# A change to a kernel

A Trainium2 kernel in raw Bass. Each change is traced through the code before it is run; then its result is given, and at the end why.

## The inputs

From the reference program:

~~~python
D_MODEL = 1024
BATCH = 1
SEQ = 128
DEPTH = 2
DEC_BATCH = 1
DEC_SEQ = 512
PAST_LEN = 128
GRID_W = 64
N_ATT_LAYERS = (DEPTH + 1) // 2
N_SSD_LAYERS = DEPTH // 2
EPS = 1e-6
MIX_W = D_MODEL
DA_HEADS = 4
DA_HD = 64
DA_QK_W = DA_HEADS * 2 * DA_HD
DA_V_W = DA_HEADS * 2 * DA_HD
POOL_W = MIX_W - DA_V_W
POOL_WINDOWS = (2, 4, 8, 16)
POOL_GROUPS = 4
POOL_GC = POOL_W // POOL_GROUPS
ATT_IN_W = 2 * DA_QK_W + DA_V_W + POOL_W
Q_BLOCK = 128
ROPE_THETA = 10000.0
ROPE_NF = DA_HD // 4
SSD_DI = 2 * D_MODEL
SSD_HEADDIM = 64
SSD_HEADS = SSD_DI // SSD_HEADDIM
SSD_GROUPS = 4
SSD_STATE = 128
SSD_CONV = 3
SSD_CHUNK = 128
SSD_XBC_W = SSD_DI + 2 * SSD_GROUPS * SSD_STATE
SSD_IN_W = SSD_DI + SSD_XBC_W + 2 * SSD_HEADS
D_FF = 2816
FFN_CONV = 3
kernel_name = "hybrid_diffusion_diffattn_pool_ssd_step"
~~~

The reference program's inputs, by name, type and shape:

~~~text
x_prompt: float32 [1, 128, 1024]
x_sample: float32 [1, 512, 1024]
cache_k: float32 [1, 1, 128, 4, 2, 64]
cache_v: float32 [1, 1, 128, 4, 128]
state_ssm_fwd: float32 [1, 1, 32, 64, 128]
state_ssm_bwd: float32 [1, 1, 32, 64, 128]
c: float32 [1, 1024]
c_ctx: float32 [1024]
ada_w: float32 [2, 1024, 6144]
ada_b: float32 [2, 6144]
norm_mix_g: float32 [2, 1024]
norm_ffn_g: float32 [2, 1024]
att_w_in: float32 [1, 1024, 2048]
att_lambda: float32 [1, 4, 64]
att_subln_g: float32 [1, 128]
pool_w: float32 [1, 4, 128, 128]
pool_scale: float32 [1, 512]
att_w_out: float32 [1, 1024, 1024]
ssd_w_in: float32 [1, 1024, 5184]
ssd_conv_w: float32 [1, 3, 3072]
ssd_conv_b: float32 [1, 3072]
ssd_dt_bias: float32 [1, 2, 32]
ssd_a_log: float32 [1, 2, 32]
ssd_d: float32 [1, 32]
ssd_norm_g: float32 [1, 2048]
ssd_w_out: float32 [1, 2048, 1024]
ffn_w_up: float32 [2, 1024, 5632]
ffn_conv_w: float32 [2, 3, 5632]
ffn_conv_b: float32 [2, 5632]
ffn_w_down: float32 [2, 2816, 1024]
final_norm_g: float32 [1024]
~~~

## The kernel

This version passes the check below. Parts that the changes do not touch are left out, as marked.

~~~python
import math
from contextlib import ExitStack
import numpy as np
import concourse.bass as bass
from concourse import mybir
F32 = mybir.dt.float32
F32R = mybir.dt.float32r
ALU = mybir.AluOpType
ACT = mybir.ActivationFunctionType
AXX = mybir.AxisListType.X
P = 128
D = 1024
KD = D // P
NP_, NS = 128, 512
W = NP_ + 1 + NS + 1
# ... lines 16 to 22 left out
FF = 2816
# ... lines 24 to 27 left out
GH = 8
# ... lines 29 to 35 left out
T_F1 = T_O + 16
# ... lines 37 to 42 stand in the diff
              ("ada_b", 96), ("ssd_norm_g", 16), ("ssd_conv_w", 72), ("ssd_conv_b", 24), ("ffn_conv_w", 264),
              ("ffn_conv_b", 88))
PARAM_AT = {}
# ... lines 46 to 53 left out
    after = {}
# ... lines 55 to 108 left out
def ssd_schedule():
    after = {}
    def put(e, q, *ev):
        after.setdefault((e, q), []).append(ev)
    for g in range(GROUPS):
# ... lines 114 to 122 left out
        for c in range(CHUNKS):
            at = (3, 6, 10, 13, 16)[c]
# ... lines 125 to 153 left out
class Steps:
    def __init__(self, eng, sem):
        self.eng, self.sem, self.n, self.off = eng, sem, 0, 0
    def __call__(self, instruction):
        instruction.then_inc(self.sem, 1)
        self.n += 1
    def wait(self):
        self.eng.wait_ge(self.sem, self.off + self.n)
    def turn(self, i, per):
        self.mark, self.per, self.off = self.n, per, i * per
    def leave(self, turns):
        assert self.n - self.mark == self.per, (self.n - self.mark, self.per)
        self.n, self.off = self.mark + turns * self.per, 0
def bc(ap, at, n):
    shape = list(ap.shape)
    return ap.unsqueeze(at).broadcast_to(shape[:at] + [n] + shape[at:])
def build(nc, A, O):
    with ExitStack() as ctx:
        base = -(-nc.sbuf_base // 32) * 32
        top = [base]
        def at(name, shape, dt, offset):
            t = nc.alloc_sbuf_tensor_at(name, shape, dt, offset=offset)
            return t, offset + -(-4 * int(np.prod(shape[1:])) // 32) * 32
# ... lines 177 to 183 stand in the diff
                assert here[0] <= end, (name, here[0])
                return t
            return alloc
# ... lines 187 to 190 left out
        pmat = fixed("pmat", [P, 4, P])
        wdt_hi = fixed("wdt_hi", [P, KD, 64], F32R)
# ... lines 193 to 200 stand in the diff
        dtb_bc = fixed("dtb_bc", [P, 64])
        a_bc = fixed("a_bc", [P, 64])
        d_bc = fixed("d_bc", [P, 32])
# ... lines 204 to 206 left out
        y_hi, _ = at("y_hi", [P, 2 * KD, W], F32R, h_at)
        g_at = top[0]
        g_hi = fixed("g_hi", [P, KD, W], F32R)
        g_lo = fixed("g_lo", [P, KD, W], F32R)
# ... lines 211 to 221 stand in the diff
        a = phase(rest_at)
        sq = [a(f"sq{i}", [P, W]) for i in range(2)]
        diag = a("diag", [P, CHUNKS, P])
# ... lines 225 to 231 stand in the diff
        for _i in range(2):
            a(f"_padt{_i}", [P, W])
        x_in = a("x_in", [P, CHUNKS, D])
# ... lines 235 to 240 stand in the diff
        fg_bc = a("fg_bc", [P, D])
        y_out = [a(f"y_out{i}", [P, D]) for i in range(2)]
        a = phase(x_at)
        rope = a("rope", [P, 2, NS])
        inv_n = a("inv_n", [P, NP_ + NS])
# ... lines 246 to 293 left out
        def bank(b, n=512, o=0):
            return ps[:, 512 * b + o:512 * b + o + n]
        def sem(name):
# ... lines 297 to 303 stand in the diff
            "x_spilled", "x_back", "rope_in", "ck_dma", "cv_dma0", "cv_dma1"))
        inv_in = sem("inv_in")
        k_stored, v_stored, acs_stored, st_in_dma, st_stored, fg_in = (sem(n) for n in (
            "k_stored", "v_stored", "acs_stored", "st_in_dma", "st_stored", "fg_in"))
        R_in, R_used = [sem("R_in0"), sem("R_in1")], sem("R_used")
        w_hi_done, w_split, mm_done = sem("w_hi_done"), sem("w_split"), sem("mm_done")
        acc_free_dve, acc_free_act = sem("acc_free_dve"), sem("acc_free_act")
        dve_step, act_step = sem("dve_step"), sem("act_step")
# ... lines 312 to 318 stand in the diff
        qkv_raw, q_roped, k_roped, v_done, smax, pexp, att_a = (sem(n) for n in (
            "qkv_raw", "q_roped", "k_roped", "v_done", "smax", "pexp", "att_a"))
        aT_done, o_copied, o_sqd, o_ms, o_root, o_dg, o_n, o_hi, pool_in, pool_y, pool_hi, g_ready = (sem(n) for n in (
            "aT_done", "o_copied", "o_sqd", "o_ms", "o_root", "o_dg", "o_n", "o_hi", "pool_in", "pool_y", "pool_hi",
            "mix_ready"))
        ffn_id, ffn_silu, hm_done, ffn_hi, f_ready = (sem(n) for n in ("ffn_id", "ffn_silu", "hm_done", "ffn_hi",
                                                                       "ffn_ready"))
        dt_mm, dt_xb, dt_exp, da_done, acs_mm, acs_done, tot_w, acs_exp, wst_done, acsT_ps, acsT_done = (
            sem(n) for n in ("dt_mm", "dt_xb", "dt_exp", "da_done", "acs_mm", "acs_done", "tot_w", "acs_exp",
                             "wst_done", "acsT_ps", "acsT_done"))
        ssd_mm, ssd_free_act, ssd_free_dve = sem("ssd_mm"), sem("ssd_free_act"), sem("ssd_free_dve")
        conv_id, conv_silu, zs_done, tok_done, xw_done, st_done, seg_done, seg_exp, cbm_done, W_done, y_done = (
            sem(n) for n in ("conv_id", "conv_silu", "zs_done", "tok_done", "xw_done", "st_done", "seg_done",
                             "seg_exp", "cbm_done", "W_done", "y_done"))
        st_copied, yg_done = sem("st_copied"), sem("yg_done")
        yn_hi, y_ready, y_sqd, y_ss, yr_ms, yr_root, yr_dg, yr_rb, yr_done = (sem(n) for n in (
            "yn_hi", "y_ready", "y_sqd", "y_ss", "yr_ms", "yr_root", "yr_dg", "yr_rb", "yr_done"))
        fin_ps, fin_y, so_x, da_read, pmat_in = sem("fin_ps"), sem("fin_y"), sem("so_x"), sem("da_read"), sem("pmat_in")
        y_stored = [sem("y_stored0"), sem("y_stored1")]
# ... lines 338 to 373 left out
        w_ao = A["att_w_out"][0].rearrange(kp, p=P)
        w_ssd = A["ssd_w_in"][0].rearrange(kp, p=P)
        w_so = A["ssd_w_out"][0].rearrange(kp, p=P)
# ... lines 377 to 383 stand in the diff
                n = 0
                srcs = {
                    "c_ctx": A["c_ctx"].rearrange("(r c) -> r c", c=P), "c": A["c"].rearrange("o (r c) -> (o r) c", c=P),
# ... lines 387 to 406 left out
            def ada(s):
                l, c0 = divmod(s * 256, 6 * D)
                src = w_ada[l][:, :, c0:c0 + 256]
                if s < 8:
                    if s >= 5:
# ... lines 412 to 420 stand in the diff
            def load(slot, t, src, k=KD):
# ... lines 422 to 427 stand in the diff
                src = A["x_prompt"][0] if c == 0 else A["x_sample"][0, (c - 1) * P:c * P, :]
# ... lines 429 to 431 left out
            sp.dma_start(lam_in[:, :, :], A["att_lambda"][0].partition_broadcast(P)).then_inc(bcast_in, 16)
# ... lines 433 to 436 left out
            sp.dma_start(d_bc[:, :], A["ssd_d"][0].partition_broadcast(P)).then_inc(bcast_in, 16)
            sp.dma_start(pmat[:, :, :], A["pool_w"][0].rearrange("g c d -> c g d")).then_inc(pmat_in, 16)
# ... lines 439 to 447 stand in the diff
            sp.dma_start(rope[:, :, :], A["tables"][:, 4 * P:4 * P + 2 * NS].rearrange("p (a b) -> p a b", a=2)
                         ).then_inc(rope_in, 16)
            sp.dma_start(ck_in[:, :, :], A["cache_k"][0, 0].rearrange("t h c d -> t h (c d)")).then_inc(ck_dma, 16)
            sp.dma_start(inv_n[:, :], A["inv_n"][0].partition_broadcast(P)).then_inc(inv_in, 16)
            for h in range(2):
# ... lines 453 to 460 stand in the diff
                    sp.dma_start(O["new_cache_v"][0, 0, :, h, :], v_tok[h % 2][:, 0, :]).then_inc(v_stored, 16)
# ... lines 462 to 464 left out
                if t in (9, 12):
                    h = 2 + (t - 9) // 3
                    sp.wait_ge(*att_end(("PV", h - 2, 4)))
                    sp.dma_start(v_tok[h % 2][:, CHUNKS, :], A["cache_v"][0, 0, :, h, :]
# ... lines 469 to 476 stand in the diff
                    sp.wait_ge(*att_end(("trk", 3)))
                    sp.dma_start(O["new_cache_k"][0, 0, :, 3, :, :].rearrange("t c d -> t (c d)"), k_out[:, :]
                                 ).then_inc(k_stored, 16)
                if t > 16:
                    sp.wait_ge(pool_y, t - 16)
                    sp.dma_start(inv_n[:, :], A["inv_n"][t - 16].partition_broadcast(P)).then_inc(inv_in, 16)
            sp.wait_ge(g_ready, 8)
# ... lines 484 to 494 stand in the diff
                    def two_pairs(i):
                        for j in range(2):
# ... lines 497 to 527 stand in the diff
            def row_loads(n, d_):
# ... lines 529 to 541 left out
            def state_stores(g):
                for d_, name in enumerate(("new_state_fwd", "new_state_bwd")):
                    dst = O[name][0, 0, g * GH:(g + 1) * GH].rearrange("(q r) p n -> (r p) q n", r=2)
                    sp.wait_ge(*ssd_end(("stT", g, d_)))
                    sp.dma_start(dst, st_out[:, :, :]).then_inc(st_stored, 16)
# ... lines 547 to 584 left out
            for c in range(CHUNKS):
                dst = O["y_prompt"][0] if c == 0 else O["y_sample"][0, (c - 1) * P:c * P, :]
# ... lines 587 to 594 left out
        def _(pool):
            nc.gpsimd.memset(ones[:, :], 1.0).then_inc(ones_done, 1)
            def split(j, t, i, k):
# ... lines 598 to 607 left out
                nc.gpsimd.tensor_tensor(w_lo[j % 2][:, 0:k, :], raw[j][:, 0:k, :], w_hi[j % 2][:, 0:k, :].bitcast(F32),
                                        ALU.subtract).then_inc(w_split, 1)
# ... lines 610 to 618 left out
        def _(pe):
            mm, tr = nc.tensor.matmul, nc.tensor.transpose
# ... lines 621 to 630 left out
            def begin(t, a_):
                pe.wait_ge(w_split, t + 1)
                if isinstance(a_, int):
                    if a_ >= 2:
# ... lines 635 to 653 stand in the diff
                    ins = mm(bank(7, 1, c), buf[:, chunk_col(c):chunk_col(c) + P], ones[:, 0:1],
                             start=isinstance(m, int) and m == 0 and c == 0,
                             stop=isinstance(m, int) and m == 7 and c == CHUNKS - 1, skip_group_check=True)
                ins.then_inc(ss_done, 1)
            def rb(src, pair=4):
                mm(bank(pair, P), ones[:, :], src[:, 0, :], start=True, stop=True)
                return mm(bank(pair + 1), ones[:, :], src[:, 1:CHUNKS, :], start=True, stop=True)
# ... lines 661 to 673 stand in the diff
            for k in range(KD):
# ... lines 675 to 682 left out
                    ss(0, k - 1, sq[(k - 1) % 2])
# ... lines 684 to 697 stand in the diff
                if kind == "mm":
                    _, t, q = ev
# ... lines 700 to 702 left out
                        pe.wait_ge(x_spilled, 16)
# ... lines 704 to 711 stand in the diff
# ... lines 712 to 743 left out
                elif kind == "T":
                    _, h, j = ev
# ... lines 746 to 750 left out
                elif kind == "PV":
                    _, h, j = ev
# ... lines 753 to 779 left out
            def out_tile(m, slot, t, n, ready=None):
                begin(t, m + A_B if isinstance(m, int) else None)
                steps(t, slot, slot, g_hi, g_lo, range(KD), ready=ready).then_inc(mm_done, 1)
            def mix_wait(k):
# ... lines 784 to 803 stand in the diff
                            pe.wait_ge(acc_free_dve, dve_accs(ap) + 2 * i + half - 2)
# ... lines 805 to 817 stand in the diff
# ... lines 818 to 820 left out
                            ready = (lambda k: pe.wait_ge(f_ready, FT * l + m0 + k + 1)) if peeled and half == 0 else None
# ... lines 822 to 854 left out
            for ev in SSD:
                kind = ev[0]
                if kind == "mm":
                    _, e, q = ev
# ... lines 859 to 1006 left out
        def _(act):
# ... lines 1008 to 1011 left out
# ... lines 1012 to 1017 stand in the diff
                act.wait_ge(xt_ps, k + 1)
                b = 4 if k % 2 == 0 else 2
                A_(xT[:, k, 0:NP_], bank(b, P), ACT.Copy)
                A_(xT[:, k, S0:S0 + NS], bank(b + 1), ACT.Copy).then_inc(xt_done, 1)
# ... lines 1022 to 1025 left out
            def norm(n):
# ... lines 1027 to 1029 left out
                for k in range(KD):
                    act.wait_ge(t_done, 8 * n + k + 1)
# ... lines 1032 to 1037 stand in the diff
            act.wait_ge(bcast_in, 64)
# ... lines 1039 to 1044 left out
            for ev in ATT:
                kind = ev[0]
                if kind == "mm":
                    _, t, q = ev
                    if q == 3 and t < 12:
# ... lines 1050 to 1059 left out
                        A_((q_raw, k_raw, v_raw)[i][:, :], acc(t % 2), ACT.Copy).then_inc(acc_free_act, 1)
# ... lines 1061 to 1074 left out
                elif kind == "S":
                    _, h, j = ev
# ... lines 1077 to 1086 left out
                elif kind == "T":
                    _, h, j = ev
# ... lines 1089 to 1091 left out
                elif kind == "PV":
                    _, h, j = ev
# ... lines 1094 to 1096 left out
                    col = chunk_col(j)
                    A_(o_sb[:, col:col + P], bank(b, P), ACT.Copy).then_inc(att_free_act, 1)
# ... lines 1099 to 1105 left out
                elif kind == "rbO":
                    h = ev[1]
                    act.wait_ge(*att_end(ev))
                    A_(g_hi[:, h, :], o_nrm[:, :], ACT.Copy).then_inc(o_hi, 1)
                elif kind == "pool":
                    g = ev[1]
                    act.wait_ge(*att_end(ev))
                    A_(g_hi[:, 4 + g, :], pmul[:, :], ACT.Copy).then_inc(pool_hi, 1)
            def square(n, m, free, buf):
                act.wait_ge(*free)
                act.wait_ge(ss_done, m + (8 * n - 1))
                A_(buf[:, :], xT_at(m), ACT.Square).then_inc(sq_ready, 1)
            def xT_at(m):
# ... lines 1119 to 1124 stand in the diff
                return par[:, bass.ds(row, 1)] if not isinstance(row, int) else par[:, row:row + 1]
            def ffn(l, t0, a0):
                wc, bcol = PARAM_AT["ffn_conv_w"] + l * 132, PARAM_AT["ffn_conv_b"] + l * 44
                n_ = 2 * l + 1
# ... lines 1129 to 1136 stand in the diff
                                if isinstance(i, int) and f0 == 0:
                                    pass
                                else:
                                    act.wait_ge(ffn_silu, i + f0)
                            elif not (isinstance(i, int) and f0 == 0):
                                act.wait_ge(hm_done, i + f0)
                            A_(buf[:, :], acc(half), ACT.Identity, bias=taps_of("", m + bcol),
                               scale=taps_of("", m + (wc + 44))).then_inc(ffn_id, 1)
                        act.wait_ge(acc_free_dve, 2 * i + dve_accs(ap))
                        A_(sg[:, :], cg[:, :], ACT.Silu).then_inc(ffn_silu, 1)
# ... lines 1147 to 1155 stand in the diff
                            for half in range(2):
# ... lines 1157 to 1173 left out
            A_(acsT[:, 0:512], ps[0:64, 512 * 6:512 * 7], ACT.Copy).then_inc(acsT_done, 1)
            A_(acsT[:, 512:640], ps[0:64, 512 * 7:512 * 7 + P], ACT.Copy).then_inc(acsT_done, 1)
# ... lines 1176 to 1183 left out
            for ev in SSD:
                kind = ev[0]
                if kind == "mm":
                    _, e, q = ev
# ... lines 1188 to 1201 left out
                    buf = conv_buf(e)
# ... lines 1203 to 1208 left out
                if kind in ("trB", "trx"):
                    for i in range(2):
                        b = ssd_wait(ev + (i,))
                        cs = slice(1, CHUNKS) if i == 0 else slice(0, 1)
                        dst = b_tok[g % 2][:, cs, :] if kind == "trB" else \
# ... lines 1214 to 1265 left out
        def _(dve):
            tt, ts, stt, cp = nc.vector.tensor_tensor, nc.vector.tensor_scalar, nc.vector.scalar_tensor_tensor, \
# ... lines 1268 to 1280 left out
            dve.wait_ge(par_ps, 1)
# ... lines 1282 to 1294 stand in the diff
                name = "norm_mix_g" if n % 2 == 0 else "norm_ffn_g"
# ... lines 1296 to 1298 left out
            def inv_root(n):
                dve.wait_ge(ss_done, 8 * n + 8)
                ts(small[:, 0:5], bank(7, 5), 1.0 / D, EPS, ALU.mult, ALU.add).then_inc(ms_done, 1)
# ... lines 1302 to 1304 left out
            def norm(n):
                inv_root(n)
                tt(diag[:, :, :], bc(ident, 1, CHUNKS), bc(small[:, 48:53], 2, P), ALU.mult).then_inc(diag_done, 1)
# ... lines 1308 to 1315 left out
                for k in range(KD):
# ... lines 1317 to 1322 left out
                        (step(ins) if s_ == 0 else ins.then_inc(t_done, 1))
# ... lines 1324 to 1332 stand in the diff
            step.wait()
# ... lines 1334 to 1340 stand in the diff
            norm(0)
# ... lines 1342 to 1361 left out
            for ev in ATT:
                kind = ev[0]
                if kind == "mm":
# ... lines 1365 to 1372 stand in the diff
                        src = acc(t % 2)
# ... lines 1374 to 1376 left out
                        cp(pb[0][:, 152:152 + NS], src[:, S0:S0 + NS]).then_inc(acc_free_dve, 1)
                        dve.wait_ge(acc_free_dve, dve_accs(t))
                        s_, lo_ = pb[0], 0
                        for d_ in range(g + 1):
# ... lines 1381 to 1383 left out
                            dst = pb[1 + d_ % 2]
# ... lines 1385 to 1387 left out
                            s_, lo_ = dst, nlo
# ... lines 1389 to 1424 left out
                elif kind == "S":
                    _, h, j = ev
# ... lines 1427 to 1434 left out
                elif kind == "T":
                    _, h, j = ev
# ... lines 1437 to 1461 left out
                elif kind == "rbO":
# ... lines 1463 to 1471 left out
                    tt(g_lo[:, h, :], o_nrm[:, :], f32(g_hi[:, h, :]), ALU.subtract).then_inc(g_ready, 1)
                elif kind == "pool":
# ... lines 1474 to 1480 left out
                    tt(g_lo[:, 4 + g, :], pmul[:, :], f32(g_hi[:, 4 + g, :]), ALU.subtract).then_inc(g_ready, 1)
            def col(t_, m):
                return t_[:, m, :] if isinstance(m, int) else t_[:, bass.ds(m, 1), :]
            def residual(l, j, m, slot):
                for s_, cols in RANGES:
                    if isinstance(m, int):
                        x_, gate = xT[:, m, cols], modc(l, j, m, s_)
                    else:
                        x_ = xT[:, bass.ds(m, 1), cols]
                        gate = mod[:, bass.ds(m + (l * 48 + j * 8), 1), s_:s_ + 1]
                    ins = stt(x_, acc(slot)[:, cols], gate, x_, ALU.mult, ALU.add)
# ... lines 1492 to 1504 stand in the diff
                wc = PARAM_AT["ffn_conv_w"] + l * 132
                n_ = 2 * l + 1
# ... lines 1507 to 1518 stand in the diff
                            step(stt(buf[:, 1:W], src[:, 0:W - 1], pcol_at(m + wc), buf[:, 1:W], ALU.mult, ALU.add))
# ... lines 1520 to 1529 stand in the diff
                        dve.wait_ge(acc_free_dve, 2 * i + (dve_accs(ap) + 1))
# ... lines 1531 to 1541 stand in the diff
                            dve.wait_ge(mm_done, 2 * i + (td + half + 1))
# ... lines 1543 to 1556 left out
            tt(c64(dt_x), c64(bank(7, 320)), bc(dtb_bc[:, :], 1, CHUNKS), ALU.add).then_inc(dt_xb, 1)
# ... lines 1558 to 1596 left out
            for ev in SSD:
                kind = ev[0]
                if kind == "mm":
                    _, e, q = ev
# ... lines 1601 to 1604 left out
                    buf = bT[g % 2] if i == 0 else cT[g % 2] if i == 1 else cx
# ... lines 1606 to 1608 left out
                    row = PARAM_AT["ssd_conv_w"] + m
# ... lines 1610 to 1681 left out
                elif kind == "yT":
# ... lines 1683 to 1685 left out
                    dst = yg[:, 4 * g:4 * g + 4, chunk_col(c):chunk_col(c) + P]
# ... lines 1687 to 1702 left out
            def so_residual(i):
                for half in range(2):
                    m = 2 * i + half
                    dve.wait_ge(mm_done, 4 * i + (T_O + 2 * half + 2))
                    buf = tn[half]
# ... lines 1708 to 1735 left out
_INS = ["x_prompt", "x_sample", "cache_k", "cache_v", "state_ssm_fwd", "state_ssm_bwd", "c", "c_ctx", "ada_w",
# ... lines 1737 to 1742 left out
def tables():
# ... lines 1744 to 1758 left out
    inv_n = np.zeros((4, NP_ + NS), np.float32)
    for g, w in enumerate(POOL_WINDOWS):
        for at, n in ((0, NP_), (NP_, NS)):
# ... lines 1762 to 1774 stand in the diff
    for name, shape in _OUTS:
        O[name] = nc.dram_tensor(f"out_{name}", shape, F32, kind="ExternalOutput").ap()
# ... lines 1777 to 1779 left out
~~~

## The check

Each version is built for the chip and then run in the instruction-level simulator with its race detector on. The run must end, and the outputs must be finite and agree with the reference within bounds. A version can fail by a data race, a semaphore race, a deadlock, NaN or inf, wrong values, a read of memory that it has not written, or a refusal by the build. The simulator fills memory that was never written with NaN and refuses most reads of bytes that still belong to an earlier tile.

## Change 1, to the kernel above

~~~diff
--- before.py
+++ after.py
@@ -37,6 +37,7 @@
 T_END = T_F1 + FFN_TILES
 A_B, A_E, A_O = T_B, T_E, T_O
 A_F1 = A_O + 8
+END = 229344
 def chunk_col(c):
     return 0 if c == 0 else S0 + (c - 1) * P
 PARAM_ROWS = (("c_ctx", 8), ("c", 8), ("norm_mix_g", 16), ("norm_ffn_g", 16), ("pool_scale", 4), ("att_subln_g", 1),
@@ -177,7 +178,7 @@
         def fixed(name, shape, dt=F32):
             t, top[0] = at(name, shape, dt, top[0])
             return t
-        def phase(start, end=229344):
+        def phase(start, end=END):
             here = [start]
             def alloc(name, shape, dt=F32):
                 t, here[0] = at(name, shape, dt, here[0])
@@ -193,8 +194,9 @@
         wdt_lo = fixed("wdt_lo", [P, KD, 64], F32R)
         early_end = top[0]
         ones = fixed("ones", [P, P])
+        pick = fixed("pick", [P, 8])
         par = fixed("par", [P, N_PARAM])
-        svec = fixed("svec", [P, KD, 2])
+        svec4 = fixed("svec4", [P, KD, 4], F32R)
         mod = fixed("mod", [P, 96, 2])
         gain1 = fixed("gain1", [P, 4, KD, 2])
         small = fixed("small", [P, 64])
@@ -211,11 +213,15 @@
         yg, _ = at("yg", [P, 2 * KD, W], F32, g_at)
         y_lo, _ = at("y_lo", [P, 2 * KD, W], F32R, g_at)
         ada0 = [at(f"ada0_{i}", [P, KD, 2 * P], F32, g_at + i * KD * 2 * P * 4)[0] for i in range(5)]
+        ada0_lo = [at(f"ada0_lo{i}", [P, KD, 2 * P], F32R, g_at + i * KD * 2 * P * 4)[0] for i in range(5)]
         raw = [fixed(f"raw{i}", [P, KD, P]) for i in range(4)]
         w_hi = [fixed(f"w_hi{i}", [P, KD, P], F32R) for i in range(2)]
         w_lo = [fixed(f"w_lo{i}", [P, KD, P], F32R) for i in range(2)]
         ada_at = top[0]
-        ada1 = fixed("ada1", [P, KD, 2 * P])
+        ada_size = KD * 2 * P * 4
+        ada1 = [fixed("ada1_0", [P, KD, 2 * P]), at("ada1_1", [P, KD, 2 * P], F32, END - 3 * ada_size)[0]]
+        ada1_lo = [at(f"ada1_lo{i}", [P, KD, 2 * P], F32R, (ada_at, END - 3 * ada_size)[i])[0] for i in range(2)]
+        ada_hi = [at(f"ada_hi{i}", [P, KD, 2 * P], F32R, END - (2 - i) * ada_size)[0] for i in range(2)]
         x_at = top[0]
         xT = fixed("xT", [P, KD, W])
         rest_at = top[0]
@@ -225,7 +231,8 @@
         tn = [a(f"tn{i}", [P, W]) for i in range(2)]
         cg, cv, sg, hm = (a(n, [P, W]) for n in ("cg", "cv", "sg", "hm"))
         rbs = a("rbs", [P, W])
-        a = phase(rest_at)
+        ada_row = [a(f"ada_row{i}", [P, 2 * P]) for i in range(2)]
+        a = phase(rest_at, END - 2 * ada_size)
         for _i in range(2):
             a(f"_pad{_i}", [P, W])
         a("_pad_d", [P, CHUNKS, P])
@@ -235,6 +242,7 @@
         par_in = a("par_in", [P, PARAM_TILES, P])
         wdt = a("wdt", [P, KD, 64])
         lam_in = a("lam_in", [P, 4, HD])
+        svec = a("svec", [P, KD, 2])
         a = phase(rest_at)
         a("_pad2", [P, 2 * W])
         a("_pad3", [P, CHUNKS, P])
@@ -297,7 +305,7 @@
             return ctx.enter_context(nc.semaphore(name))
         raw_in = [sem(f"raw_in{i}") for i in range(4)]
         ada0_in = [sem(f"ada0_in{i}") for i in range(5)]
-        ada1_in = sem("ada1_in")
+        ada1_in = [sem("ada1_in0"), sem("ada1_in1")]
         consts_in, par_dma, x_dma, bcast_in, wdt_in, ones_done = (sem(n) for n in
                                                        ("consts_in", "par_dma", "x_dma", "bcast_in", "wdt_in", "ones_done"))
         x_spilled, x_back, rope_in, ck_dma, cv_dma0, cv_dma1 = (sem(n) for n in (
@@ -312,7 +320,8 @@
         par_ps, par_done, svec_done, memset_done, xt_ps, xt_done, wdt_hi_done, lam_e = (sem(n) for n in (
             "par_ps", "par_done", "svec_done", "memset_done", "xt_ps", "xt_done", "wdt_hi_done", "lam_e"))
         abc_done, lam_s = sem("abc_done"), sem("lam_s")
-        ada_mm, mod_done = sem("ada_mm"), sem("mod_done")
+        ada_hi_done, ada_split, ada_mm, ada_rows, ada_cols, mod_done = (sem(n) for n in (
+            "ada_hi_done", "ada_split", "ada_mm", "ada_rows", "ada_cols", "mod_done"))
         sq_ready, ss_done, ms_done, root_done, diag_done, rb_done, t_done, h_hi_done, h_ready = (sem(n) for n in (
             "sq_ready", "ss_done", "ms_done", "root_done", "diag_done", "rb_done", "t_done", "h_hi_done", "h_ready"))
         att_mm, att_free_act, att_free_dve = sem("att_mm"), sem("att_free_act"), sem("att_free_dve")
@@ -377,7 +386,19 @@
         w_up = [A["ffn_w_up"][l].rearrange(kp, p=P) for l in range(2)]
         w_dn = [A["ffn_w_down"][l].rearrange(kp, p=P) for l in range(2)]
         w_ada = [A["ada_w"][l].rearrange(kp, p=P) for l in range(2)]
-        ADA_A, ADA_B, ADA_F = 8, 11, 20
+        ADA_F = 20
+        ADA_B = ((8, 9), (10, 11), (12, 13), (14, 15), (16,), (17,), (18,), (19,))
+        ADA_PAIRS = (8, 6, 0)
+        def ada_bufs(s, half=None):
+            j = s % 2 if half is None else half
+            if half is None and s < 8:
+                return ada0[s % 5], ada_hi[j], ada0_lo[s % 5], tn[j]
+            return ada1[j], ada_hi[j], ada1_lo[j], ada_row[j]
+        def ada_landed(s, half=None):
+            if half is None and s < 8:
+                return ada0_in[s % 5], 16 * (s // 5 + 1)
+            return (ada1_in[s % 2], 16 * ((s - 8) // 2 + 1)) if half is None else \
+                (ada1_in[half], 8 * (s + (2 - half)) - 64)
         @block.sync
         def _(sp):
             def param_rows():
@@ -412,9 +433,9 @@
                         sp.wait_ge(ada_mm, s - 4)
                     sp.dma_start(ada0[s % 5][:, :, :], src).then_inc(ada0_in[s % 5], 16)
                 else:
-                    if s > 8:
-                        sp.wait_ge(ada_mm, s)
-                    sp.dma_start(ada1[:, :, :], src).then_inc(ada1_in, 16)
+                    if s > 9:
+                        sp.wait_ge(ada_mm, s - 1)
+                    sp.dma_start(ada1[s % 2][:, :, :], src).then_inc(ada1_in[s % 2], 16)
             def weight(t, src, k):
                 if not (isinstance(t, int) and t < 4):
                     sp.wait_ge(w_split, t - 3)
@@ -422,6 +443,7 @@
                 weight(t, src, k)
                 sp.dma_start(raw[slot][:, 0:k, :], src).then_inc(raw_in[slot], 16)
             sp.dma_start(consts[:, :], A["tables"][:, 0:4 * P]).then_inc(consts_in, 16)
+            sp.dma_start(pick[0:4, 0:2], A["pick"]).then_inc(consts_in, 16)
             assert param_rows() == N_PAR_DMA
             ada(0)
             for c in range(CHUNKS):
@@ -439,9 +461,8 @@
             sp.dma_start(wdt[:, :, :], w_ssd[:, :, DI + 3072:DI + 3072 + 64]).then_inc(wdt_in, 16)
             for t in range(4):
                 load(t, t, w_att[:, :, att_col(t):att_col(t) + P])
-            for s in range(5, 8):
+            for s in range(5, 9):
                 ada(s)
-            ada(8)
             sp.wait_ge(h_ready, 8)
             sp.dma_start(scr_x, xT[:, :, :]).then_inc(x_spilled, 16)
             sp.wait_ge(x_spilled, 16)
@@ -453,8 +474,6 @@
                 sp.dma_start(v_tok[h][:, CHUNKS, :], A["cache_v"][0, 0, :, h, :]).then_inc((cv_dma0, cv_dma1)[h], 16)
             for t in range(4, 16):
                 load(t % 4, t, w_att[:, :, att_col(t):att_col(t) + P])
-                if t < 6:
-                    ada(t + 5)
                 if t % 3 == 2 and t < 14:
                     h = t // 3 - 1
                     sp.wait_ge(*att_end(("trv", h)))
@@ -469,8 +488,6 @@
                                  ).then_inc((cv_dma0, cv_dma1)[h % 2], 16)
             for t in range(16, 20):
                 load(t % 4, t, w_ao[:, :, (t - 16) * P:(t - 15) * P])
-                if t == 16:
-                    ada(ADA_B)
                 if t == 17:
                     sp.wait_ge(*att_end(("trv", 3)))
                     sp.dma_start(O["new_cache_v"][0, 0, :, 3, :], v_tok[1][:, 0, :]).then_inc(v_stored, 16)
@@ -484,11 +501,13 @@
             sp.wait_ge(k_stored, 64)
             sp.wait_ge(v_stored, 64)
             sp.dma_start(xT[:, :, :], scr_x).then_inc(x_back, 16)
+            ada(9)
             for t in range(20, 24):
                 load(t % 4, t, w_ao[:, :, (t - 16) * P:(t - 15) * P])
-                ada(ADA_B + t - 19)
-            for s in range(5, 9):
-                ada(ADA_B + s)
+                if t > 20:
+                    ada(2 * t - 32)
+                    ada(2 * t - 31)
+            ada(16)
             def ffn(l, t0):
                 for p, (m0, n) in enumerate(PARTS):
                     first = 2 * m0 + 8 * p + t0
@@ -497,31 +516,27 @@
                             for half in range(2):
                                 col = half * FF + m0 * P + (2 * i + j) * P
                                 load(2 * j + half, first + 4 * i + 2 * j + half, w_up[l][:, :, bass.ds(col, P)])
-                            if l == 0:
-                                for rep in range(2 if p == 2 else 1):
-                                    yield_ada(p, i, j, rep)
-                    def yield_ada(p, i, j, rep):
-                        if p < 2:
-                            s = ADA_F + 8 * p + 2 * i + j
-                        else:
-                            s = ADA_F + 16 + 4 * i + 2 * j + rep
-                        sp.wait_ge(ada_mm, s)
-                        c0 = (s - 24) * 256
-                        sp.dma_start(ada1[:, :, :], w_ada[1][:, :, bass.ds(c0, 256)]).then_inc(ada1_in, 16)
-                    if l == 0 and p == 0:
-                        for i in range(4):
-                            for j in range(2):
-                                for half in range(2):
-                                    col = half * FF + (2 * i + j) * P
-                                    load(2 * j + half, first + 4 * i + 2 * j + half, w_up[l][:, :, col:col + P])
-                                ada(ADA_F + 2 * i + j)
+                    if l == 0 and p < 2:
+                        for i in range(2 * n):
+                            col = (i % 2) * FF + (m0 + i // 2) * P
+                            load(i % 4, first + i, w_up[l][:, :, col:col + P])
+                            if p == 0:
+                                ada(17 + i)
+                            elif 5 <= i < 15:
+                                ada(33 + i)
                     else:
                         with sp.Fori(0, n // 2) as i:
                             two_pairs(i)
                     down = first + 2 * n
-                    with sp.Fori(0, 2) as i:
-                        for j in range(4):
-                            load(j, down + 4 * i + j, w_dn[l][:, m0:m0 + n, bass.ds((4 * i + j) * P, P)], n)
+                    if l == 0 and p == 0:
+                        for i in range(8):
+                            load(i % 4, down + i, w_dn[l][:, m0:m0 + n, i * P:(i + 1) * P], n)
+                            if i < 5:
+                                ada(33 + i)
+                    else:
+                        with sp.Fori(0, 2) as i:
+                            for j in range(4):
+                                load(j, down + 4 * i + j, w_dn[l][:, m0:m0 + n, bass.ds((4 * i + j) * P, P)], n)
             ffn(0, T_F0)
             sp.wait_ge(h_ready, 24)
             sp.dma_start(scr_x, xT[:, :, :]).then_inc(x_spilled, 16)
@@ -635,19 +650,26 @@
                         pe.wait_ge(*acc_free(a_ - 2))
             def h_wait(n):
                 return lambda k: pe.wait_ge(h_ready, 8 * n + k + 1)
-            def ada_step(s):
-                buf = ada0[s % 5] if isinstance(s, int) and s < 8 else ada1
-                if isinstance(s, int) and s < 8:
-                    pe.wait_ge(ada0_in[s % 5], 16 * (s // 5 + 1))
-                else:
-                    pe.wait_ge(ada1_in, 16 * (s - 7))
+            def ada_step(s, half=None):
+                _, hi, lo, _ = ada_bufs(s, half)
+                pe.wait_ge(ada_split, s + 1)
+                if not (isinstance(s, int) and s == 0):
+                    pe.wait_ge(ada_rows, s)
+                for k in range(KD):
+                    if k:
+                        mm(bank(6, 2 * P)[0:2, :], svec4[:, k, 0:2], lo[:, k, :], start=False, stop=False)
+                    ins = mm(bank(6, 2 * P)[0:4, :], svec4[:, k, :], hi[:, k, :], start=k == 0, stop=k == KD - 1)
+                    if not k:
+                        mm(bank(6, 2 * P)[0:2, :], svec4[:, k, 0:2], lo[:, k, :], start=False, stop=False)
+                ins.then_inc(ada_mm, 1)
+            def ada_turn(s, half=None, b=5):
+                row = ada_bufs(s, half)[3]
+                pe.wait_ge(ada_rows, s + 1)
                 if not (isinstance(s, int) and s == 0):
                     pe.wait_ge(mod_done, s)
                 for j in range(2):
-                    for k in range(KD):
-                        ins = mm(bank(6, 2, 2 * j), buf[:, k, j * P:(j + 1) * P], svec[:, k, :], start=k == 0,
-                                 stop=k == KD - 1)
-                ins.then_inc(ada_mm, 1)
+                    ins = mm(bank(b, 2, 2 * j), row[0:4, j * P:(j + 1) * P], pick[0:4, 0:2], start=True, stop=True)
+                ins.then_inc(ada_cols, 1)
             def ss(n, m, buf):
                 pe.wait_ge(sq_ready, 8 * n + m + 1)
                 for c in range(CHUNKS):
@@ -661,13 +683,12 @@
             def norm_rb(n):
                 pe.wait_ge(diag_done, n + 1)
                 rb(diag).then_inc(rb_done, 1)
-            pe.wait_ge(consts_in, 16)
+            pe.wait_ge(consts_in, 32)
             pe.wait_ge(par_dma, 16 * N_PAR_DMA)
             for i in range(PARAM_TILES):
                 m = min(P, N_PARAM - i * P)
                 ins = tr(bank(4, m, i * P) if i < 4 else bank(5, m), par_in[0:m, i, :], ident[0:m, 0:m])
             ins.then_inc(par_ps, 1)
-            pe.wait_ge(svec_done, 1)
             ada_step(0)
             pe.wait_ge(par_done, 1)
             pe.wait_ge(x_dma, 16 * CHUNKS)
@@ -684,14 +705,14 @@
             ss(0, 7, sq[1])
             for s in range(1, 8):
                 ada_step(s)
+                ada_turn(s - 1, b=0)
+            ada_turn(7, b=0)
             norm_rb(0)
             def att_begin(key):
                 u = ATT_USE[key]
                 if u >= 2:
                     who, n = ATT_END[u - 2]
                     pe.wait_ge(att_free_act if who == "act" else att_free_dve, n)
-                else:
-                    pe.wait_ge(mod_done, ADA_B)
                 return 4 + 2 * (u % 2)
             for ev in ATT:
                 kind = ev[0]
@@ -704,8 +725,6 @@
                     ins = steps(t, t % 2, t % 2, h_hi, h_lo, (2 * q, 2 * q + 1), ready=h_wait(0) if t == 0 else None)
                     if q == 3:
                         ins.then_inc(mm_done, 1)
-                        if t < 3:
-                            ada_step(ADA_A + t)
                     continue
                 if kind == "S":
                     _, h, j = ev
@@ -784,20 +803,21 @@
                 pe.wait_ge(g_ready, 8)
             for m in range(8):
                 out_tile(m, m % 2, T_B + m, 1, mix_wait if m == 0 else None)
-                ada_step(ADA_B + m)
-                if m == 7:
-                    ada_step(ADA_B + 8)
+                for s in ADA_B[m]:
+                    ada_step(s)
+                    if s > 8:
+                        ada_turn(s - 1)
                 if m:
                     ss(1, m - 1, sq[(m - 1) % 2])
+            ada_turn(19)
             ss(1, 7, sq[1])
             norm_rb(1)
             def ffn(l, t0, a0):
                 n_ = 2 * l + 1
                 for p, (m0, n) in enumerate(PARTS):
                     tp, ap = t0 + 2 * m0 + 8 * p, a0 + 2 * m0 + 8 * p
-                    ada0_s = ADA_F + (8 * p if p < 2 else 16)
-                    per = (2 if p == 2 else 1) if l == 0 else 0
-                    def pair(i, peeled):
+                    s0 = ADA_F + 16 * p
+                    def pair(i, peeled, ada):
                         for half in range(2):
                             t = tp + 2 * i + half
                             pe.wait_ge(w_split, t + 1)
@@ -805,13 +825,21 @@
                             steps(t, half, half, h_hi, h_lo, range(KD),
                                   ready=h_wait(n_) if peeled and p == 0 and half == 0 else None
                                   ).then_inc(mm_done, 1)
-                            if per == 2:
-                                ada_step(ada0_s + 2 * i + half)
-                        if per == 1:
-                            ada_step(ada0_s + i)
-                    pair(0, True)
-                    with pe.Fori(1, n) as i:
-                        pair(i, False)
+                            if ada:
+                                s = 2 * i + (s0 + half)
+                                ada_step(s, half)
+                                if not (peeled and s == ADA_F):
+                                    ada_turn(2 * i + (s0 + half - 1), 1 - half)
+                    n_ada = ADA_PAIRS[p] if l == 0 else 0
+                    pair(0, True, n_ada > 0)
+                    if n_ada:
+                        with pe.Fori(1, n_ada) as i:
+                            pair(i, False, True)
+                    if p == 1 and n_ada:
+                        ada_turn(47)
+                    if max(n_ada, 1) < n:
+                        with pe.Fori(max(n_ada, 1), n) as i:
+                            pair(i, False, False)
                     td, ad = tp + 2 * n, ap + 2 * n
                     def down(i, peeled):
                         for half in range(2):
@@ -1012,6 +1040,15 @@
             for s_, name in enumerate(("c_ctx", "c")):
                 ins = A_(svec[:, :, s_], par[:, PARAM_AT[name]:PARAM_AT[name] + KD], ACT.Silu)
             ins.then_inc(svec_done, 1)
+            act.wait_ge(svec_done, 1)
+            A_(svec4[:, :, 0:2], svec[:, :, :], ACT.Copy).then_inc(svec_done, 1)
+            def ada_high(s, half=None):
+                raw_, hi, _, _ = ada_bufs(s, half)
+                act.wait_ge(*ada_landed(s, half))
+                if not (isinstance(s, int) and s < 2):
+                    act.wait_ge(ada_mm, s - 1)
+                A_(hi[:, :, :], raw_[:, :, :], ACT.Copy).then_inc(ada_hi_done, 1)
+            ada_high(0)
             act.wait_ge(memset_done, 1)
             act.wait_ge(ones_done, 1)
             for k in range(KD):
@@ -1032,6 +1069,8 @@
                     for s_, cols in enumerate((slice(0, NP_), slice(S0, S0 + NS))):
                         ins = A_(h_hi[:, k, cols], tn[k % 2][:, cols], ACT.Identity, bias=modc(l, j, k, s_))
                     ins.then_inc(h_hi_done, 1)
+            for s in range(1, 8):
+                ada_high(s)
             act.wait_ge(wdt_in, 16)
             A_(wdt_hi[:, :, :], wdt[:, :, :], ACT.Copy).then_inc(wdt_hi_done, 1)
             norm(0)
@@ -1119,6 +1158,8 @@
                 return xT[:, m, :] if isinstance(m, int) else xT[:, bass.ds(m, 1), :]
             act.wait_ge(x_back, 16)
             for m in range(8):
+                for s in ADA_B[m]:
+                    ada_high(s)
                 square(1, m, (acc_free_dve, dve_accs(A_B + m)), sq[m % 2])
             norm(1)
             def taps_of(name, row):
@@ -1129,8 +1170,10 @@
                 for p, (m0, n) in enumerate(PARTS):
                     tp, ap = t0 + 2 * m0 + 8 * p, a0 + 2 * m0 + 8 * p
                     f0 = FT * l + m0
-                    def pair(i):
+                    def pair(i, ada):
                         for half, buf in enumerate((cg, cv)):
+                            if ada:
+                                ada_high(2 * i + (ADA_F + 16 * p + half), half)
                             act.wait_ge(mm_done, 2 * i + (tp + half + 1))
                             m = i + (m0 + FT * half)
                             if half == 0:
@@ -1147,9 +1190,12 @@
                         act.wait_ge(hm_done, i + (f0 + 1))
                         dst = g_hi[:, i, :] if isinstance(i, int) else g_hi[:, bass.ds(i, 1), :]
                         A_(dst, hm[:, :], ACT.Copy).then_inc(ffn_hi, 1)
-                    pair(0)
-                    with act.Fori(1, n) as i:
-                        pair(i)
+                    n_ada = ADA_PAIRS[p] if l == 0 else 0
+                    pair(0, n_ada > 0)
+                    for lo_, hi_ in ((1, n_ada), (max(n_ada, 1), n)):
+                        if lo_ < hi_:
+                            with act.Fori(lo_, hi_) as i:
+                                pair(i, lo_ < n_ada)
                     if p == 2:
                         ad = ap + 2 * n
                         def down(i):
@@ -1282,13 +1328,20 @@
             step(cp(par[:, 0:512], bank(4)))
             step.wait()
             cp(par[:, 512:N_PARAM], bank(5, N_PARAM - 512)).then_inc(par_done, 1)
-            def mod_evac(s):
+            def ada_low(s, half=None):
+                raw_, hi, lo, _ = ada_bufs(s, half)
+                dve.wait_ge(ada_hi_done, s + 1)
+                tt(lo[:, :, :], raw_[:, :, :], f32(hi[:, :, :]), ALU.subtract).then_inc(ada_split, 1)
+            def ada_row_out(s, half=None):
                 dve.wait_ge(ada_mm, s + 1)
+                cp(ada_bufs(s, half)[3][0:4, 0:2 * P], bank(6, 2 * P)[0:4, :]).then_inc(ada_rows, 1)
+            def mod_evac(s, b=5):
+                dve.wait_ge(ada_cols, s + 1)
                 if isinstance(s, int):
                     dst, bias = mod[:, 2 * s:2 * s + 2, :], par[:, PARAM_AT["ada_b"] + 2 * s:PARAM_AT["ada_b"] + 2 * s + 2]
                 else:
                     dst, bias = mod[:, bass.ds(2 * s, 2), :], par[:, bass.ds(2 * s + PARAM_AT["ada_b"], 2)]
-                tt(dst, bank(6, 4).rearrange("p (a b) -> p a b", b=2), bc(bias, 2, 2), ALU.add).then_inc(mod_done, 1)
+                tt(dst, bank(b, 4).rearrange("p (a b) -> p a b", b=2), bc(bias, 2, 2), ALU.add).then_inc(mod_done, 1)
             def gains(n, after):
                 dve.wait_ge(mod_done, after)
                 l, j = n // 2, 1 + 3 * (n % 2)
@@ -1324,9 +1377,11 @@
                     if k:
                         low(k - 1)
                 low(KD - 1)
-            mod_evac(0)
-            dve.wait_ge(wdt_hi_done, 1)
-            step(tt(wdt_lo[:, :, :], wdt[:, :, :], f32(wdt_hi[:, :, :]), ALU.subtract))
+            dve.wait_ge(svec_done, 2)
+            step(tt(svec4[:, :, 2:4], svec[:, :, :], f32(svec4[:, :, 0:2]), ALU.subtract))
+            ada_low(0)
+            ada_row_out(0)
+            ada_low(1)
             dve.wait_ge(bcast_in, 64)
             step(tt(lam_in[:, 0, :], lam_in[:, 0, :], lam_in[:, 1, :], ALU.mult))
             step(tt(lam_in[:, 2, :], lam_in[:, 2, :], lam_in[:, 3, :], ALU.mult))
@@ -1334,7 +1389,13 @@
             step(nc.vector.tensor_reduce(small[:, 16:17], lam_in[:, 0, :], AXX, ALU.add))
             nc.vector.tensor_reduce(small[:, 17:18], lam_in[:, 2, :], AXX, ALU.add).then_inc(lam_s, 1)
             for s in range(1, 8):
-                mod_evac(s)
+                if s < 7:
+                    ada_low(s + 1)
+                ada_row_out(s)
+                mod_evac(s - 1, 0)
+            mod_evac(7, 0)
+            dve.wait_ge(wdt_hi_done, 1)
+            step(tt(wdt_lo[:, :, :], wdt[:, :, :], f32(wdt_hi[:, :, :]), ALU.subtract))
             gains(0, 8)
             step(ts(small[:, 22:23], pcol("att_subln_g"), 1.0 - LAM_INIT, None, ALU.mult))
             step.wait()
@@ -1365,8 +1426,6 @@
                     _, t, q = ev
                     if q != 3:
                         continue
-                    if t < 3:
-                        mod_evac(ADA_A + t)
                     if t >= 12:
                         g = t - 12
                         dve.wait_ge(mm_done, t + 1)
@@ -1492,13 +1551,16 @@
                     (step(ins) if s_ == 0 else ins.then_inc(acc_free_dve, 1))
             dve.wait_ge(x_back, 16)
             for m in range(8):
+                for s in ADA_B[m]:
+                    ada_low(s)
+                for s in ADA_B[m]:
+                    ada_row_out(s)
+                    if s > 8:
+                        mod_evac(s - 1)
+                dve.wait_ge(mod_done, ADA_B[m][-1])
                 dve.wait_ge(mm_done, T_B + m + 1)
-                if m == 0:
-                    mod_evac(ADA_B)
                 residual(0, 2, m, m % 2)
-                if m:
-                    mod_evac(ADA_B + m)
-            mod_evac(ADA_B + 8)
+            mod_evac(19)
             gains(1, 20)
             norm(1)
             def ffn(l, t0, a0):
@@ -1507,12 +1569,13 @@
                 for p, (m0, n) in enumerate(PARTS):
                     tp, ap = t0 + 2 * m0 + 8 * p, a0 + 2 * m0 + 8 * p
                     f0 = FT * l + m0
-                    ada0_s = ADA_F + (8 * p if p < 2 else 16)
-                    per = (2 if p == 2 else 1) if l == 0 else 0
+                    s0 = ADA_F + 16 * p
                     def pcol_at(r):
                         return par[:, r:r + 1] if isinstance(r, int) else par[:, bass.ds(r, 1)]
-                    def pair(i):
+                    def pair(i, ada):
                         for half, buf in enumerate((cg, cv)):
+                            if ada:
+                                ada_low(2 * i + (s0 + half), half)
                             m = i + (m0 + FT * half)
                             dve.wait_ge(ffn_id, 2 * i + (2 * f0 + half + 1))
                             src = acc(half)
@@ -1520,10 +1583,10 @@
                             step.wait()
                             stt(buf[:, 0:W - 1], src[:, 1:W], pcol_at(m + (wc + 88)), buf[:, 0:W - 1], ALU.mult,
                                 ALU.add).then_inc(acc_free_dve, 1)
-                            if per == 2:
-                                mod_evac(2 * i + (ada0_s + half))
-                        if per == 1:
-                            mod_evac(i + ada0_s)
+                            if ada:
+                                ada_row_out(2 * i + (s0 + half), half)
+                                if not (isinstance(i, int) and s0 + half == ADA_F):
+                                    mod_evac(2 * i + (s0 + half - 1))
                         dve.wait_ge(ffn_silu, i + (f0 + 1))
                         if not (isinstance(i, int) and f0 == 0):
                             dve.wait_ge(f_ready, i + f0)
@@ -1531,11 +1594,16 @@
                         tt(hm[:, :], sg[:, :], cv[:, :], ALU.mult).then_inc(hm_done, 1)
                         dve.wait_ge(ffn_hi, i + (f0 + 1))
                         tt(col(g_lo, i), hm[:, :], f32(col(g_hi, i)), ALU.subtract).then_inc(f_ready, 1)
-                    pair(0)
-                    with dve.Fori(1, n) as i:
-                        step.turn(i - 1, 2)
-                        pair(i)
-                    step.leave(n - 1)
+                    n_ada = ADA_PAIRS[p] if l == 0 else 0
+                    pair(0, n_ada > 0)
+                    for lo_, hi_ in ((1, n_ada), (max(n_ada, 1), n)):
+                        if lo_ < hi_:
+                            with dve.Fori(lo_, hi_) as i:
+                                step.turn(i - lo_, 2)
+                                pair(i, lo_ < n_ada)
+                            step.leave(hi_ - lo_)
+                        if p == 1 and n_ada and lo_ == 1:
+                            mod_evac(47)
                     td = tp + 2 * n
                     def down(i):
                         for half in range(2):
@@ -1762,13 +1830,14 @@
             t = np.arange(n)
             inv_n[g, at:at + n] = 1.0 / (np.clip(t + w // 2, 0, n) - np.clip(t - w // 2, 0, n))
     return np.concatenate([eye, le, le.T, rot, np.cos(ang), np.sin(ang)], axis=1).astype(np.float32), inv_n
+PICK = np.array([[1, 0], [0, 1], [1, 0], [0, 1]], np.float32)
 def kernel(**inputs):
     import concourse.bacc as bacc
     from concourse.bass_utils import run_bass_kernel_spmd
     nc = bacc.Bacc("TRN2", target_bir_lowering=False, num_devices=1)
     arrays, A, O = {}, {}, {}
     table, inv_n = tables()
-    for name, a in [(n, inputs[n]) for n in _INS] + [("tables", table), ("inv_n", inv_n)]:
+    for name, a in [(n, inputs[n]) for n in _INS] + [("tables", table), ("inv_n", inv_n), ("pick", PICK)]:
         a = np.ascontiguousarray(a)
         arrays[f"in_{name}"] = a
         A[name] = nc.dram_tensor(f"in_{name}", a.shape, mybir.dt.from_np(a.dtype), kind="ExternalInput").ap()
~~~

### Trace

1. Hunks in order.
   - `END` is named. `pick` and `svec4` become fixed, and `svec` moves to the `x_in` phase.
   - `ada0_lo` and `ada1_lo` alias the raw slots. `ada1_1` sits at END-24576 and `ada_hi` at END-16384. `ada_row` joins the FFN phase.
   - New semaphores are `ada_hi_done`, `ada_split`, `ada_rows`, `ada_cols` and a split `ada1_in`.
   - SP moves the ada loads and unrolls the loads of FFN 0 part 0 and the up loads of part 1.
   - PE computes rows in bank 6 and turns them through `pick` into bank 0 or 5.
   - ACT and DVE gain high, low, row and evac calls. `PICK` is a new input.

2. Algebra. The high matmul has M=4, N=256. Rows 0-1 are high·high and rows 2-3 are low·high. The `lo` matmul adds to rows 0-1. The turn has K=4 and computes row.T @ `[[1,0],[0,1],[1,0],[0,1]]`, so it sums rows 0+2 and 1+3. The result is [128,2], as `mod_evac` expects. Output [4,256] is 1 KiB per partition, inside one bank. At k=0 the start matmul covers all four rows before the `start=False` one, so its bits are set first. In the turn the second start clears bits, not the data of columns 0-1, as the PSUM page of the Trainium skill states.

3. Space. W rows take 2592 bytes. The FFN phase is 9·2592+2560+2048 = 27936. The `x_in` phase is 4·2592+2560+20480+2560+2048+1024+64 = 39104, and must end by 229344-16384 = 212960, so the assertion bounds `rest_at` at 173856. The FFN phase then ends by 201792, below `ada1_1` at 204768. Fixed growth is 32+128-64 = 96 bytes. The base and some phases are left out, so no total can be formed.

4. Who writes `svec4` before PE reads it? ACT copies columns 0:2 and raises `svec_done` to 2. DVE waits for 2, writes 2:4, then runs `ada_low(0)`, which raises `ada_split`. PE waits for `ada_split` 1. The DVE queue is FIFO, and the later instruction starts only after the pipe empties. `pick` is covered by `consts_in` 32, the total of its two DMAs. Any other `consts_in` waiter is in omitted lines.

5. Start-up by hand. PE stops at `ada_step(0)`: `ada_split` 1 needs par, svec and slot 0, none of which needs later PE work. DVE then stops at `ada_low(1)` until ACT finishes the xT copies. The printed copies use only PE and ACT. At s=1 DVE does low(2) (high(2) needs `ada_mm` 1), row 1 (`ada_mm` 2), evac 0 (`ada_cols` 1). PE does step 1 then turn 0. At s=7 there is row 7, evac 6, then evac 7. No cycle.

6. Reuse early on. `ada_high(s)` waits `ada_mm` s-1, which is step s-2, the last user of that `ada_hi`. Is raw overwritten too soon by `lo`? `ada_low` waits for `ada_hi_done`, so ACT has read it, and its own access is elementwise in place. `ada(5)` waits `ada_mm` 1, freeing slot 0. Row 2 overwrites `tn[0]` after evac 0 waited for turn 0. Norm 0 uses `tn` after evac 7, so turn 7 has read it.

7. The removed `mod_done` wait in `att_begin`. Could attention reach bank 6 while row 7 is read? Attention starts with tile 0 and `h_wait(0)`. `h_ready` follows norm 0, which follows row 7 and evac 7 on DVE. Banks 4, 5 and 7 are finished by the same point. Bank 0 is freed the same way.

8. `ada(9)` writes high attention memory. It follows `g_ready` 8 and both stored counts of 64. ACT writes `ada_hi` only after `x_back`, which SP issues after those waits. Slot 8 lies in fixed `ada1_0`.

9. Output projection. m=0: ACT high 8 and 9; DVE low 8, low 9, row 8, row 9, evac 8; PE step 8, step 9, turn 8. The residual waits `mod_done` 9, and gate row 16 belongs to step 8. m=1: `ada(10)` needs `ada_mm` 9 and `ada(11)` needs 10, both already reached. m=7: wait 19, while gate row 23 is step 11. Evac 19 gives 20 before `gains(1, 20)`. Turn 19 in bank 5 is evacuated before `diag_done` lets `norm_rb(1)` write banks 4-5.

10. SP in the FFN, where a load queue could block. Part 0: `ada(17+i)` follows load 24+i, which needs tile 20+i split. Step 17+i runs after tile 21+i, so that split is already past. At i=15, `ada(32)` waits `ada_mm` 31. Down loads bring 33-37: `ada(35)` follows load 42 and needs tile 38 split, while step 35 follows tile 39. Part 1: `ada(38)` follows load 53 (tile 49 split), and step 38 follows tile 50. Loads 38-47 end at i=14. All 48 steps are present.

11. Counts with registers. `8*(s+(2-half))-64` gives 112 for s=20, half 0 and 112 for s=21, half 1; the integer form gives 16·7. For s=47 it gives 320, also 16·20. Each semaphore has one DMA in flight, because the next load waits for the step that consumed the last.

12. FFN trips. PE: tile, step s, turn s-1. DVE: low s, convolution, row s, evac s-1. ACT: high s before its `mm_done` wait. Only s=20 skips its turn, on both PE and DVE. Part 1 starts with turn 35 and evac 35; turn 47 has evac 47 after trip 5. `step` counts 2 per trip; part 1 runs 1..5 and then 6..7 with offsets from zero. Bank 5 is next written by turn 20, after row 20, hence after DVE finished norm 1.

13. Does the FFN gate read unordered `mod`? Rows 40-47 come from steps 20-23. PE waits `mod_done` before the next turn and DVE waits that `ada_cols`, so the writes are ordered long before the down residual.

14. Weighing. No printed line yields a cycle, an early read or a wrong index. What remains is the unseen space total and whether some omitted `consts_in` wait still asks for 16. The riskiest new access is `ada_row_out` reusing a row buffer, closed by `dve.wait_ge(ada_cols, s + 1)`. The forecast is a pass.

Verdict before the run: it passes the check (chance of passing: 77 in 100).

### Result

The version passed the check.

## Why change 1 passed

A near version failed with a data race:

~~~text
RaceCondition: Single-core race (core 0)
READ(mod_57) without proper synchronization with prior op WRITE(mod_57) which is DVE instruction #367, but this READ is only synchronized with DVE instructions through #365.
Prior Instruction I-13275 : DVE TensorTensor wait:S[ada_cols]>=9 out=[dt.float32@mod_57_set+32:[[192, 128], [1, 4]]] in=[dt.float32@ps_set+2560:[[4096, 128], [1, 4]], dt.float32@par_55_set+69:[[613, 128], [1, 2], [0, 2]]] op=AluOpType.add  update:S[mod_done]++1
[cut]
~~~

From that version to this one:

~~~diff
--- before.py
+++ after.py
@@ -1558,4 +1558,5 @@
                     if s > 8:
                         mod_evac(s - 1)
+                dve.wait_ge(mod_done, ADA_B[m][-1])
                 dve.wait_ge(mm_done, T_B + m + 1)
                 residual(0, 2, m, m % 2)
~~~

The easiest place to break is the output projection's gate read on DVE. `mod_evac(s - 1)` with s=9 writes `mod[:, 16:18, :]`. A few queue places later, `residual(0, 2, m, m % 2)` at m=0 reads `mod` row 16 as its gate.

In the kernel before the change, the evacuation next to the m=0 residual was `mod_evac(ADA_B)`, step 11, which writes rows 22 and 23. Rows 16 and 17 had been written much earlier, during attention. Moving steps 8 to 10 here brings writer and reader together.

This version adds `dve.wait_ge(mod_done, ADA_B[m][-1])`. At m=0 it asks for 9, the count after evacuations 0 to 8. Later trips ask for 11, 13, 15, 16, 17, 18 and 19, each the full count at that point.

The near version differs only by that line. Its message names a DVE write waiting on `ada_cols` 9 at `mod` offset 32, which is row 16 times 2, step 8's evacuation. The read is ordered only through DVE #365, while the write is #367. The rule comes from the message: DVE queue order does not order a DVE read after a DVE write. The Trainium skill's VectorE page agrees: the DRAIN does not make a same-engine read-after-write safe.

The trace in hindsight. The forecast was right. Step 9 decided it: it found `mod_done` 9 ahead of the residual and tied row 16 to step 8. Step 14 ranked the row-buffer reuse as riskiest, while the near version shows the `mod` read to be a real edge.

Step 9 is false in "both already reached". Load 21 waits only for `w_split` 18, and no printed line puts that after steps 8 and 9. SP may stop at `ada(10)` until `ada_mm` 9. That is harmless, because steps 8 and 9 need nothing that SP issues later: slots 8 and 9, tile 16 and `x_back` all come before `ada(10)`.

Step 4 is false in "the later instruction starts only after the pipe empties". The same VectorE page says that an instruction which is not held starts earlier, and that the DRAIN is not a data-visibility fence. The pass shows that the detector accepts the `ada_split` wait before PE reads `svec4`; it does not bear out that reason, which is the very assumption that fails for `mod` in the near version.

Steps 3 and 14 left the space total and the other `consts_in` waits to lines not printed. The pass settles both for this build and simulator; a chip run is not run.

To carry over. When a change moves a Vector write of a small table next to a Vector read of it, check which rows each touches and that a semaphore wait that covers the write, or an explicit drain, stands between them, since queue order does not order that pair.
